# A change to a kernel

A Trainium2 kernel in Tile. Each change is traced through the code before it is run; then its result is given, and at the end why.

## The inputs

From the reference program:

~~~python
D_MODEL = 1024
BATCH = 1
SEQ = 512
DEPTH = 1
N_META = 16
BLOCK = 128
PAD = BLOCK - N_META
EPS = 1e-6
NEG = -1e30
SSD_INNER = 2 * D_MODEL
SSD_HEADDIM = 64
SSD_HEADS = SSD_INNER // SSD_HEADDIM
SSD_GROUPS = 4
SSD_HPG = SSD_HEADS // SSD_GROUPS
SSD_STATE = 128
SSD_CONV = 4
SSD_XBC = SSD_INNER + 2 * SSD_GROUPS * SSD_STATE
ATT_HEADS = 16
ATT_KV_HEADS = 2
ATT_HEADDIM = 64
ATT_GQ = ATT_HEADS // ATT_KV_HEADS
WINDOW = 128
ATT_Q = ATT_HEADS * ATT_HEADDIM
ATT_KV = ATT_KV_HEADS * ATT_HEADDIM
REL_BUCKETS = 32
REL_MAX_DIST = 128
D_FF = 2816
FFN_CONV = 3
N_BRANCH = 2
IN_WIDTHS = (SSD_INNER, SSD_XBC, SSD_HEADS, ATT_Q, ATT_KV, ATT_KV, D_MODEL, D_MODEL)
D_IN_PROJ = SSD_INNER + SSD_XBC + SSD_HEADS + ATT_Q + 2 * ATT_KV + N_BRANCH * D_MODEL
HG_HEADS = 8
HG_DIM = 128
HG_WIDTH = HG_HEADS * HG_DIM
HG_CHUNK = 32
MLA_HEADS = 8
QK_NOPE = 128
QK_ROPE = 64
QK_DIM = QK_NOPE + QK_ROPE
V_DIM = 128
Q_LORA = 3 * D_MODEL // 8
KV_LORA = D_MODEL // 4
Q_BLOCK = 128
def setup_inputs(seed=0):
    out = dict(first_inputs(seed))
    for name, value in second_inputs(seed + 1).items():
        if name != "x":
            out[name + "_2"] = value
    return out
def setup_inputs(seed=0):
    import zlib
    import numpy as np
    out = dict(_drawn_inputs(seed))
    spreads = {}
    factors = {'ssd_conv_b': 6.981,
     'attn_sinks': 8.0,
     'ffn_conv_b': 8.0,
     'norm_g_2': 5.985,
     'b_gate_2': 8.0,
     'lb_logits_2': 8.0,
     'hg_norm_g_2': 28.236,
     'q_a_g_2': 8.0,
     'kv_a_g_2': 8.0,
     'final_norm_g_2': 7.762}
    for name, (base, spread) in spreads.items():
        noise = np.random.default_rng([zlib.crc32(name.encode()), seed]).standard_normal(out[name].shape)
        drawn = base * np.exp(spread * noise) if base else spread * noise
        out[name] = __import__('jax').numpy.asarray(drawn.astype(out[name].dtype))
    for name, factor in factors.items():
        out[name] = (out[name] * factor).astype(out[name].dtype)
    return out
~~~

## The kernel

This version passes the check below. Parts that the changes do not touch are left out, as marked.

~~~python
import math
from contextlib import ExitStack
import numpy as np
import concourse.bacc as bacc
import concourse.bass as bass
import concourse.tile as tile
from concourse import mybir
from concourse._compat import with_exitstack
from concourse.bass_utils import run_bass_kernel_spmd
F32 = mybir.dt.float32
F32R = mybir.dt.float32r
BF16 = mybir.dt.bfloat16
I32 = mybir.dt.int32
U8 = mybir.dt.uint8
AF = mybir.ActivationFunctionType
ALU = mybir.AluOpType
AX = mybir.AxisListType
D = 1024
NT = 528
NO = 514
T0 = NT - NO
NX = 512
CH = 106
NCH = 5
NTP = CH * NCH
ROWS = 103
EPS = 1e-6
NEG = -1e30
NFF = 22
_PP = {}
# ... lines 31 to 38 left out
NPP = _n
_BP = {"dtb": NPP, "alog": NPP + 32, "sink": NPP + 64}
NBP = 80
class Ctx:
    pass
def split_hl(g, src, hi, lo, scale=None):
    nc = g.nc
    if scale is None:
        nc.scalar.activation(hi, src, AF.Copy)
        nc.vector.tensor_tensor(lo, src, hi.bitcast(F32), ALU.subtract)
    else:
        nc.scalar.activation(hi, src, AF.Copy, scale=scale)
        nc.vector.scalar_tensor_tensor(lo, src, scale, hi.bitcast(F32), ALU.mult, ALU.subtract)
def wload(g, src, nk=8, eng=None):
    nc = g.nc
    with g.tc.high_priority():
        raw = g.wp.tile([128, 1024], F32, name="wraw", tag="wraw", bufs=2)
        n = nk * 128
        nc.sync.dma_start(out=raw[:, :n], in_=src[:, :n])
        hi = g.wp.tile([128, 8, 128], F32R, name="whi", tag="whi", bufs=3)
        lo = g.wp.tile([128, 8, 128], F32R, name="wlo", tag="wlo", bufs=3)
        hf = hi.rearrange("p a b -> p (a b)")
        lf = lo.rearrange("p a b -> p (a b)")
# ... lines 62 to 64 left out
def gemm(g, ps, slots, rhs, c0, n):
    nc = g.nc
    last = len(slots) - 1
    for i, ((wh, wl), (uh, ul)) in enumerate(zip(slots, rhs)):
        a = uh[:, c0:c0 + n]
        b = ul[:, c0:c0 + n]
        nc.tensor.matmul(ps, wh, a, start=(i == 0), stop=False)
        nc.tensor.matmul(ps, wh, b, start=False, stop=False)
        nc.tensor.matmul(ps, wl, a, start=False, stop=(i == last))
def slots_of(units, sel=None):
    out = []
    for hi, lo in units:
        for k in range(8):
            out.append((hi[:, k, :], lo[:, k, :]))
    return out if sel is None else [out[i] for i in sel]
def rsqrt(g, x, p, n, scale, tag, eps=EPS):
    nc = g.nc
    ms = g.tiny.tile([128, 32], F32, name="rq_m", tag="rq_m", bufs=2)[:p, :n]
    u = g.tiny.tile([128, 32], F32, name="rq_u", tag="rq_u", bufs=2)[:p, :n]
    y = g.tiny.tile([128, 32], F32, name="rq_y", tag=f"rq_{tag}", bufs=2)[:p, :n]
    nc.vector.tensor_scalar(ms, x, scale, eps, ALU.mult, ALU.add)
    nc.vector.tensor_scalar(y.bitcast(I32), ms.bitcast(I32), -0.5, float(0x5F3759DF), ALU.mult, ALU.add)
    for _ in range(3):
        nc.vector.tensor_tensor(u, y, y, ALU.mult)
        nc.vector.scalar_tensor_tensor(u, u, -0.5, ms, ALU.mult, ALU.mult)
        nc.vector.scalar_tensor_tensor(y, u, 1.5, y, ALU.add, ALU.mult)
    return y
def psum(g, tag="t"):
    return g.pp.tile([128, 512], F32, name=f"ps_{tag}", tag=tag, bufs=g.psb[tag])
def bcast_rows(g, dst, y, rows, nchunk, ntok, fac=1.0, tag="t"):
    nc = g.nc
    per = 512 // rows
    for c0 in range(0, nchunk, per):
        c1 = min(nchunk, c0 + per)
        ps = psum(g, tag)
        for c in range(c0, c1):
            m = min(rows, ntok - c * rows)
            nc.tensor.matmul(ps[:, (c - c0) * rows:(c - c0) * rows + m], y[:m, c:c + 1].broadcast_to([m, 128]), g.ident[:m, :m], start=True, stop=True)
        e = min(ntok, c1 * rows)
        nc.scalar.activation(dst[:, c0 * rows:e], ps[:, :e - c0 * rows], AF.Copy, scale=fac)
class SumSq:
    def __init__(self, g, pool, rows, nchunk, ntok, tag="ssq", bufs=1, sqtag="sq", sqbufs=2):
        self.g, self.pool, self.rows, self.nchunk, self.ntok = g, pool, rows, nchunk, ntok
        self.tag, self.bufs, self.sqtag, self.sqbufs = tag, bufs, sqtag, sqbufs
        self.parts = []
    def add(self, src, scale=None):
# ... lines 111 to 116 left out
        tag, bufs = (self.sqtag, self.sqbufs) if self.parts else (self.tag, self.bufs)
        sq = self.pool.tile([128, w], F32, name="sq", tag=tag, bufs=bufs)
# ... lines 119 to 122 left out
    def sums(self, ptag="t"):
        nc = self.g.nc
        ps = psum(self.g, ptag)
        r = self.rows
        m = len(self.parts) - 1
        for i, t in enumerate(self.parts):
            for c in range(self.nchunk):
                nc.tensor.matmul(
                    ps[:r, c:c + 1], t[:, c * r:(c + 1) * r], self.g.ones[:, 0:1],
                    start=(i == 0 and c == 0), stop=(i == m and c == self.nchunk - 1))
        return ps[:r, :self.nchunk]
    def rstd(self, width, tag, ptag="t"):
        return rsqrt(self.g, self.sums(ptag), self.rows, self.nchunk, 1.0 / width, tag)
def pcol(g, name, i=0, n=1):
    return g.par[:, _PP[name] + i:_PP[name] + i + n]
def evac_mul(g, dst, ps_list, R, r0):
    o = 0
    for ps, n in ps_list:
        g.nc.vector.tensor_tensor(dst[:, o:o + n], ps[:, :n], R[:, r0 + o:r0 + o + n], ALU.mult)
        o += n
def proj(g, w, rhs, c0, halves, tag="g"):
    out = []
    sl = slots_of([w])[:len(rhs)]
    for n in halves:
        ps = psum(g, tag)
        gemm(g, ps[:, :n], sl, rhs, c0, n)
        out.append((ps, n))
        c0 += n
    return out
def scaled(g, pool, name, src, n, f):
    t = pool.tile([128, n], F32, name=name, tag=name)
    g.nc.vector.tensor_scalar(t, pcol(g, src, 0, n), f, None, ALU.mult)
    return t
H1 = (264, 264)
H2 = (258, 256)
def r3(t):
    return t.rearrange("p (c s) -> p c s", s=CH)
class Mixer:
    def __init__(self, g, mp):
        self.g, self.mp = g, mp
        self.nc = g.nc
        self.fills = []
    def fill(self, n):
        for _ in range(min(n, len(self.fills))):
            self.fills.pop(0)()
    def load(self):
        g, nc, mp = self.g, self.nc, self.mp
        self.R = mp.tile([128, NT], F32, name="R", tag="R")
        self.u = []
        with g.tc.tile_pool(name="ld", bufs=1, side="right", reuse_waits="tile") as lp:
            hs, acc = [], {}
            for k in range(8):
                h = lp.tile([128, NT], F32, name="h0", tag="h0", bufs=8)
# ... lines 176 to 180 left out
            for k, h in enumerate(hs):
                hi = mp.tile([128, NT], F32R, name=f"uh{k}", tag="uh", bufs=8)
                lo = mp.tile([128, NT], F32R, name=f"ul{k}", tag="ul", bufs=8)
# ... lines 184 to 186 left out
                sq = lp.tile([128, NT], F32, name="sq", tag=f"sq{k}")
# ... lines 188 to 203 left out
    def steps(self, wk, dp):
        g, nc = self.g, self.nc
        wd = [t.rearrange("p a b -> p (a b)") for t in self.w0]
        slots = [tuple(t[:, k * 32:k * 32 + 32] for t in wd) for k in range(8)]
        dtf = wk.tile([32, NTP], F32, name="dtf", tag="ec", bufs=2)
# ... lines 209 to 218 left out
        sm = lambda nm: wk.tile([128, NCH, 32], F32, name=nm, tag=nm, bufs=1)
# ... lines 220 to 240 left out
        ea = wk.tile([128, 32], F32, name="ea", tag="ea", bufs=1)
# ... lines 242 to 252 left out
        cst = wk.tile([32, NTP], F32, name="cst", tag="ec", bufs=2)
# ... lines 254 to 258 left out
        csd = dp.tile([32, NTP], F32, name="csd", tag="csd", bufs=1)
        nc.sync.dma_start(out=csd, in_=cst)
        self.dt, self.cs, self.dst, self.dec, self.csd = dt, cs, dst, dec, csd
    def conv_tile(self, wk, unit, ci, dest):
        g, nc = self.g, self.nc
        pl = proj(g, wload(g, g.a["w_in"][unit]), self.u, 0, H1)
        xr = wk.tile([128, 3 + NT], F32, name="xr", tag="xr", bufs=2)
        nc.gpsimd.memset(xr[:, 0:3], 0.0)
        evac_mul(g, xr[:, 3:], pl, self.R, 0)
        cv = wk.tile([128, NT], F32, name="cv", tag="cv", bufs=2)
# ... lines 269 to 275 left out
    def group_tiles(self, wk, gi):
        B = wk.tile([128, NTP], F32, name="B", tag="B", bufs=2)
        C = wk.tile([128, NTP], F32, name="C", tag="C", bufs=2)
        xs = [self.g.up.tile([128, NTP], F32, name="xs", tag="xs", bufs=8) for _ in range(4)]
        base = gi * 10
        jobs = [lambda: self.conv_tile(wk, base, 16 + gi, B), lambda: self.conv_tile(wk, base + 1, 20 + gi, C)]
        for i in range(4):
            jobs.append(lambda i=i: self.conv_tile(wk, base + 2 + i, gi * 4 + i, xs[i]))
        return (B, C, xs), jobs
    def group_start(self, wk, gi, tiles):
        g, nc = self.g, self.nc
        B, C, xs = tiles
        cbm = wk.tile([128, NTP], F32, name="cbm", tag="cbm", bufs=1)
# ... lines 289 to 297 left out
        bt = wk.tile([128, 4, 128], F32, name="bt", tag="bt", bufs=1)
# ... lines 299 to 303 left out
    def pair_a(self, wk, gi, i):
# ... lines 305 to 308 left out
        xd = wk.tile([128, NCH, 128], F32, name="xd", tag="xd", bufs=2)
# ... lines 310 to 318 left out
        xe = wk.tile([128, 4, 128], F32, name="xe", tag="xe", bufs=1)
# ... lines 320 to 323 left out
        for k in range(2):
            E = wk.tile([128, NTP], F32, name="E", tag="E", bufs=4)
# ... lines 326 to 332 left out
        ec = wk.tile([128, NTP], F32, name="ec", tag="ec", bufs=2)
# ... lines 334 to 339 left out
        S = wk.tile([128, 4, 128], F32, name="S", tag="S", bufs=2)
# ... lines 341 to 348 left out
    def pair_b(self, wk, gi, i, parts):
        g, nc = self.g, self.nc
        xd, Es, ec, S, C, x = parts
        pl = proj(g, wload(g, g.a["w_in"][gi * 10 + 6 + i]), self.u, T0, H2)
        z = wk.tile([128, NO], F32, name="z", tag="z", bufs=2)
        evac_mul(g, z, pl, self.R, T0)
        gt = wk.tile([128, NO], F32, name="gt", tag="gt", bufs=2)
# ... lines 356 to 361 left out
        y = wk.tile([128, NTP], F32, name="y", tag="y", bufs=1)
        dsk = pcol(g, "dskip", gi * 4 + i)
        for c0, c1 in ((0, 3), (3, 5)):
            yd = psum(g, "a")
            for c in range(c0, c1):
                for k in range(2):
                    nc.tensor.matmul(
                        yd[k * 64:k * 64 + 64, (c - c0) * CH:(c - c0 + 1) * CH], xd[:CH, c, k * 64:k * 64 + 64],
                        Es[k][:CH, c * CH:(c + 1) * CH], start=True, stop=True)
            cc = slice(c0 * CH, c1 * CH)
            nc.vector.scalar_tensor_tensor(y[:, cc], x[:, cc], dsk, yd[:, :(c1 - c0) * CH], ALU.mult, ALU.add)
        nc.gpsimd.tensor_tensor(y[:, CH:], y[:, CH:], ec[:, CH:], ALU.add)
# ... lines 374 to 378 left out
        hi = self.mp.tile([128, NO], F32R, name="yh", tag="yh", bufs=4)
        lo = self.mp.tile([128, NO], F32R, name="yl", tag="yl", bufs=4)
        split_hl(g, gt, hi, lo, pcol(g, "ssdn", gi * 4 + i))
        self.rhs.append((hi, lo))
    def group_end(self, wk, gi):
        g = self.g
        rg = self.ssq.rstd(2048.0, "g", "o")
        Rg = self.mp.tile([128, NO], F32, name="Rg", tag="Rg", bufs=2)
        bcast_rows(g, Rg, rg, ROWS, 5, NO, 0.5, "o")
        rhs = self.rhs
        return [lambda c2=c2: self.branch(wk, gi, c2, rhs, Rg) for c2 in range(4)]
    def branch(self, wk, gi, c2, rhs, Rg):
        g, nc = self.g, self.nc
        w = wload(g, g.a["w_ssd"][gi * 4 + c2])
        for k in range(2):
# ... lines 394 to 396 left out
            t = acc if gi == 0 else self.mp.tile([128, NO], F32, name="bt2", tag="bt2", bufs=2)
# ... lines 398 to 404 left out
    def kv_jobs(self):
        g, nc, mp = self.g, self.nc, self.mp
        base = 40
        self.kt = mp.tile([128, NT], F32, name="kt", tag="kt")
        self.vt = mp.tile([128, NT], F32, name="vt", tag="vt")
        self.qs = []
        def q(j):
            pl = proj(g, wload(g, g.a["w_in"][base + 2 + j]), self.u, T0, H2)
            t = g.up.tile([128, NTP], F32, name="q", tag="xs", bufs=8)
            o = 0
            for ps, n in pl:
                nc.vector.scalar_tensor_tensor(t[:, o:o + n], ps[:, :n], 0.125, self.R[:, T0 + o:T0 + o + n], ALU.mult, ALU.mult)
                o += n
            self.qs.append(t)
        return [
            lambda: evac_mul(g, self.kt, proj(g, wload(g, g.a["w_in"][base]), self.u, 0, H1), self.R, 0),
            lambda: evac_mul(g, self.vt, proj(g, wload(g, g.a["w_in"][base + 1]), self.u, 0, H1), self.R, 0),
        ] + [lambda j=j: q(j) for j in range(8)]
    def attention(self, wk, nfill):
        g, nc = self.g, self.nc
        kt, vt, qs = self.kt, self.vt, self.qs
        KO = (0, 144, 416, 688, 960)
        kx = wk.tile([128, 960], F32, name="kx", tag="kx")
        for b in range(4):
            t, n = (16, 128) if b == 0 else (16 + 128 * (b - 1), 256)
            nc.gpsimd.tensor_copy(kx[0:64, KO[b]:KO[b] + n], kt[0:64, t:t + n])
            nc.gpsimd.tensor_copy(kx[0:64, KO[b] + n:KO[b + 1]], kt[0:64, 0:16])
            if b:
                nc.gpsimd.tensor_copy(kx[64:128, KO[b]:KO[b] + 16], kt[64:128, 0:16])
                nc.gpsimd.tensor_copy(kx[64:128, KO[b] + 16:KO[b + 1]], kt[64:128, t:t + 256])
            else:
                nc.gpsimd.tensor_copy(kx[64:128, 0:144], kt[64:128, 0:144])
        half = (slice(0, 64), slice(64, 128))
        kh = [wk.tile([128, 960], F32R, name=f"kh{k}", tag=f"kh{k}") for k in range(2)]
        kl = wk.tile([128, 960], F32R, name="kl", tag="kl")
        for k in range(2):
            r = half[k]
            nc.scalar.activation(kh[k][r, :], kx[r, :], AF.Copy)
            nc.vector.tensor_tensor(kl[r, :], kx[r, :], kh[k][r, :].bitcast(F32), ALU.subtract)
            nc.vector.tensor_copy(kh[k][half[1 - k], :], kh[k][r, :].bitcast(F32))
        kbd = wk.tile([128, 32], F32, name="kbd", tag="kbd")
        nc.gpsimd.memset(kbd, 0.0)
        nc.gpsimd.tensor_copy(kbd[0:64, 0:16], kt[0:64, 0:16])
        nc.gpsimd.tensor_copy(kbd[64:128, 16:32], kt[64:128, 0:16])
        vtok = wk.tile([128, 4, 128], F32, name="vtok", tag="vtok")
        px = psum(g)
        for b in range(4):
            nc.tensor.transpose(px[:, b * 128:(b + 1) * 128], vt[:, 16 + b * 128:144 + b * 128], g.ident)
        nc.scalar.activation(vtok.rearrange("p a b -> p (a b)"), px, AF.Copy)
        vbd = wk.tile([128, 32], F32, name="vbd", tag="vbd")
        nc.gpsimd.memset(vbd, 0.0)
        nc.gpsimd.tensor_copy(vbd[0:64, 0:16], vt[0:64, 0:16])
        nc.gpsimd.tensor_copy(vbd[64:128, 16:32], vt[64:128, 0:16])
        vm = wk.tile([32, 128], F32, name="vm", tag="vm")
        px = psum(g)
        nc.tensor.transpose(px[:32, :128], vbd, g.ident)
        nc.scalar.activation(vm, px[:32, :128], AF.Copy)
        sink = g.par[:, _BP["sink"]:_BP["sink"] + 16]
        hb = wk.tile([2, 256], F32, name="hb", tag="hb")
        nc.sync.dma_start(out=hb, in_=g.a["bias_h"])
        ph = psum(g)
        for j in range(8):
            nc.tensor.matmul(ph[:2, j * 32:(j + 1) * 32], qs[j][:, 0:2], kbd, start=True, stop=True)
        sh = wk.tile([2, 256], F32, name="sh", tag="sh")
        nc.vector.tensor_tensor(sh, ph[:2, :256], hb, ALU.add)
        sh3 = sh.rearrange("p (h k) -> p h k", k=16)
        t1 = lambda nm: wk.tile([2, 16], F32, name=nm, tag=nm)
        mh, eh, rh = t1("mh"), t1("eh"), t1("rh")
        nc.vector.tensor_reduce(mh, sh3, axis=AX.X, op=ALU.max)
        nc.vector.tensor_tensor(mh, mh, sink[:2], ALU.max)
        nc.vector.tensor_tensor(sh3, sh3, mh.unsqueeze(2).broadcast_to([2, 16, 16]), ALU.subtract)
        nc.vector.tensor_tensor(eh, sink[:2], mh, ALU.subtract)
        nc.scalar.activation(sh, sh, AF.Exp)
        nc.scalar.activation(eh, eh, AF.Exp)
# ... lines 479 to 485 left out
        pth = wk.tile([32, 16], F32, name="pth", tag="pth")
        nc.vector.tensor_copy(pth, ph[:32, :16])
        ph = psum(g)
        for j in range(8):
            nc.tensor.matmul(ph[:, j * 2:j * 2 + 2], vm, pth[:, j * 2:j * 2 + 2], start=True, stop=True)
        halo = wk.tile([128, 16], F32, name="halo", tag="halo")
        nc.vector.tensor_copy(halo, ph[:, :16])
        def scores(j):
            q = qs[j]
            bias = wk.tile([128, 2, 272], F32, name="bias", tag="bias", bufs=2)
            bias0 = wk.tile([128, 2, 144], F32, name="bias0", tag="bias0", bufs=2)
            nc.sync.dma_start(out=bias, in_=g.a["bias"][j])
            nc.sync.dma_start(out=bias0, in_=g.a["bias0"][j])
            s = wk.tile([128, 4, 544], F32, name="s", tag="s", bufs=2)
            mx = wk.tile([128, 4, 2], F32, name="mx", tag="mx", bufs=2)
            sm = wk.tile([128, 4, 2], F32, name="sm", tag="sm", bufs=2)
            es = wk.tile([128, 4, 2], F32, name="es", tag="es", bufs=2)
            qx = []
            for k in range(2):
                t = wk.tile([128, 512], F32R, name="qx", tag=f"qx{k}", bufs=2)
                r = half[k]
                nc.scalar.activation(t[r, :], q[r, 2:NO], AF.Copy)
                nc.vector.tensor_tensor(t[half[1 - k], :], q[r, 2:NO], t[r, :].bitcast(F32), ALU.subtract)
                qx.append(t)
            lay = lambda b, k: (s[:, b, k * 272:(k + 1) * 272] if b else s[:, 0, k * 144:(k + 1) * 144])
            for b in range(4):
                for k in range(2):
                    n = 272 if b else 144
                    keys, cols = slice(KO[b], KO[b + 1]), slice(b * 128, (b + 1) * 128)
                    ps = psum(g, "a")
                    nc.tensor.matmul(ps[:, :n], qx[k][:, cols], kh[k][:, keys], start=True, stop=False)
                    nc.tensor.matmul(ps[:, :n], qx[k][half[k], cols], kl[half[k], keys], start=False, stop=True)
                    nc.vector.tensor_tensor_reduce(
                        out=lay(b, k), in0=ps[:, :n], in1=(bias if b else bias0)[:, k, :], scale=1.0,
                        scalar=sink[:, 2 * j + k:2 * j + k + 1], op0=ALU.add, op1=ALU.max, accum_out=mx[:, b, k:k + 1])
            snk = sink[:, 2 * j:2 * j + 2].unsqueeze(1).broadcast_to([128, 4, 2])
            nc.vector.tensor_tensor(es, snk, mx, ALU.subtract)
            nc.vector.tensor_scalar(mx, mx, -1.0, None, ALU.mult)
            for b in range(4):
# ... lines 525 to 533 left out
        def values(j, s):
            q = qs[j]
            ptm = wk.tile([32, 512], F32, name="ptm", tag="ptm", bufs=2)
            pm = psum(g)
            for b in range(4):
                m0 = 256 if b else 128
                nc.tensor.transpose(pm[:32, b * 128:(b + 1) * 128], s[:, b, m0:m0 + 32], g.ident)
            nc.vector.tensor_copy(ptm, pm[:32, :])
            pv = psum(g, "o")
            for b in range(4):
                pt = wk.tile([128, 2, 2, 128], F32, name="pt", tag="pt", bufs=3)
                ptf = pt.rearrange("p a b c -> p (a b c)")
                px = psum(g)
                if b:
                    for k in range(2):
                        for t in range(2):
                            c0 = k * 288 + t * 128
                            nc.tensor.transpose(px[:, (k * 2 + t) * 128:(k * 2 + t + 1) * 128], s[:, b, c0:c0 + 128], g.ident)
                    nc.scalar.activation(ptf, px, AF.Copy)
                else:
                    for k in range(2):
                        nc.tensor.transpose(px[:, k * 128:(k + 1) * 128], s[:, 0, k * 160:k * 160 + 128], g.ident)
                    nc.scalar.activation(pt[:, :, 1, :], px[:, :256].rearrange("p (a c) -> p a c", a=2), AF.Copy)
                cols = slice(b * 128, (b + 1) * 128)
                nc.tensor.matmul(pv[:, cols], vm, ptm[:, cols], start=(b == 0), stop=False)
                for k in range(2):
                    rows = slice(k * 64, k * 64 + 64)
                    if b:
                        nc.tensor.matmul(pv[rows, cols], vtok[:, b - 1, rows], pt[:, k, 0, :], start=False, stop=False)
                    nc.tensor.matmul(pv[rows, cols], vtok[:, b, rows], pt[:, k, 1, :], start=False, stop=(b == 3))
            nc.scalar.activation(q[:, 2:NO], pv, AF.Copy)
            nc.vector.tensor_copy(q[:, 0:2], halo[:, 2 * j:2 * j + 2])
        prev = scores(0)
        for j in range(8):
            nxt = scores(j + 1) if j < 7 else None
            values(j, prev)
            prev = nxt
            self.fill(nfill[j])
    def gate_tile(self, pool, s, ct, bufs, tag):
        g, nc = self.g, self.nc
        pl = proj(g, wload(g, g.a["w_in"][50 + 8 * s + ct]), self.u, T0, H2)
        t = pool.tile([128, NO], F32, name="gate", tag=tag, bufs=bufs)
        evac_mul(g, t, pl, self.R, T0)
        nc.scalar.activation(t, t, AF.Tanh, scale=0.5, bias=g.gb[:, 8 * s + ct:8 * s + ct + 1])
        return t
    def gate_jobs(self):
        g, nc = self.g, self.nc
        self.ga = []
        def ssd(ct):
            t = self.gate_tile(self.mp, 0, ct, 2, "bt2")
            nc.vector.scalar_tensor_tensor(self.acc[ct], t, 1.0, self.acc[ct], ALU.add, ALU.mult)
        def att(ct):
            tag, bufs = ("gx", 3) if ct < 3 else (("yh", "yl")[ct % 2], 4)
            self.ga.append(self.gate_tile(self.mp, 1, ct, bufs, tag))
        return [lambda ct=ct: ssd(ct) for ct in range(8)], [lambda ct=ct: att(ct) for ct in range(8)]
def first_mixer(g, h1):
    nc, tc = g.nc, g.tc
    with ExitStack() as ctx:
        mp = ctx.enter_context(tc.tile_pool(name="mix", bufs=1, side="left", reuse_waits="tile"))
        m = Mixer(g, mp)
        m.load()
        m.acc = [g.up.tile([128, NO], F32, name=f"acc{i}", tag="acc", bufs=8) for i in range(8)]
        with tc.tile_pool(name="ssd", bufs=1, side="right", reuse_waits="tile") as wk, \
                tc.tile_pool(name="ssdd", bufs=1, space=bass.MemoryType.DRAM) as dp:
# ... lines 598 to 602 left out
            for gi in range(4):
                if gi < 3:
                    nxt, jobs = m.group_tiles(wk, gi + 1)
                else:
                    nxt, jobs = None, m.kv_jobs()
                m.group_start(wk, gi, tiles)
# ... lines 609 to 625 left out
        with tc.tile_pool(name="att", bufs=1, side="right", reuse_waits="tile") as wk:
# ... lines 627 to 629 left out
        g.hp = g.ctx.enter_context(tc.tile_pool(name="h1", bufs=1, side="right", reuse_waits="tile"))
        h1 += [g.hp.tile([128, NO], F32, name=f"h1_{i}", tag=f"h1_{i}") for i in range(8)]
        with tc.tile_pool(name="atb", bufs=1, side="right", reuse_waits="tile") as hp:
            hl = []
            for j in range(8):
                hi = hp.tile([128, NO], F32R, name=f"ah{j}", tag=f"ah{j}")
                lo = hp.tile([128, NO], F32R, name=f"al{j}", tag=f"al{j}")
# ... lines 637 to 639 left out
            for ct in range(8):
# ... lines 641 to 648 left out
                hi = mp.tile([128, NT], F32R, name="mh", tag="uh", bufs=8)
                lo = mp.tile([128, NT], F32R, name="ml", tag="ul", bufs=8)
# ... lines 651 to 660 left out
def ffn(g, h1):
    nc, tc = g.nc, g.tc
    with ExitStack() as ctx:
        up = g.up
        ap = ctx.enter_context(tc.tile_pool(name="ffa", bufs=1, side="left", reuse_waits="tile"))
        wk = ctx.enter_context(tc.tile_pool(name="ffw", bufs=1, side="right", reuse_waits="tile"))
        R = up.tile([128, NO], F32, name="R2", tag="R")
        ssq = SumSq(g, wk, ROWS, 5, NO)
        u = []
        for k in range(8):
            hi = up.tile([128, NO], F32R, name=f"fh{k}", tag="xs", bufs=8)
            lo = up.tile([128, NO], F32R, name=f"fl{k}", tag="acc", bufs=8)
# ... lines 673 to 677 left out
        for f in range(NFF):
            cv = []
            for s in range(2):
                ci = s * NFF + f
                pl = proj(g, wload(g, g.a["w_ffn_in"][2 * f + s]), u, 0, H2)
                x = wk.tile([128, NO], F32, name="fx", tag="x", bufs=4)
                evac_mul(g, x, pl, R, 0)
                c = wk.tile([128, NX], F32, name="fc", tag="c", bufs=4)
# ... lines 686 to 692 left out
            hi = ap.tile([128, NX], F32R, name=f"aH{f}", tag=f"aH{f}")
            lo = ap.tile([128, NX], F32R, name=f"aL{f}", tag=f"aL{f}")
# ... lines 695 to 709 left out
def norm512(g, y, dst, fac=1.0):
    bcast_rows(g, dst, y, 128, 4, NX, fac)
class Block2:
    SIZES = {
        "y": 14, "lf": 8, "kk": 8, "ki": 2, "ko": 2, "v": 2, "q": 2, "kt": 2, "z": 2, "S": 2, "o": 2,
    }
    def __init__(self, g, h2):
        self.g, self.nc, self.h2 = g, g.nc, h2
    def t(self, tag, shape=(128, NX), dt=F32, name=None):
        return self.wk.tile(list(shape), dt, name=name or tag, tag=tag, bufs=self.SIZES.get(tag, 1))
    def proj(self, w, rhs, tag="g"):
        (ps, _), = proj(self.g, w, rhs, 0, (NX,), tag)
        return ps
    def win(self, i, tag="g"):
        return self.proj(wload(self.g, self.g.a["w_in2"][i]), self.u, tag)
    def mulR(self, dst, ps, R, fac=1.0):
        if fac == 1.0:
            self.nc.vector.tensor_tensor(dst, ps, R, ALU.mult)
        else:
            self.nc.vector.scalar_tensor_tensor(dst, ps, fac, R, ALU.mult, ALU.mult)
    def norms(self, pool):
# ... lines 731 to 734 left out
        for k in range(8):
            x = h2[k][:, 2:]
            hi = g.up.tile([128, NX], F32R, name=f"vh{k}", tag="xs", bufs=8)
            lo = g.up.tile([128, NX], F32R, name=f"vl{k}", tag="acc", bufs=8)
# ... lines 739 to 743 left out
        m = g.tiny.tile([128, 4], F32, name="m12", tag="m12")
# ... lines 745 to 748 left out
        self.R = g.up.tile([128, NX], F32, name="R3", tag="R")
        norm512(g, r12, self.R)
        return r1, r12
    def block_input(self, k):
        x = self.h2[k][:, 2:]
        self.nc.vector.scalar_tensor_tensor(x, x, pcol(self.g, "nfin", k), self.R1, ALU.mult, ALU.mult)
# ... lines 755 to 778 left out
    def hgrn_a(self, h):
# ... lines 780 to 783 left out
        ki = self.t("ki")
        nc.scalar.activation(ki, b, AF.Exp, scale=-1.0)
# ... lines 786 to 792 left out
        dec = self.wk.tile([128, 4, 4], F32, name="dec2", tag="dec2", bufs=2)
        nc.scalar.activation(dec.rearrange("p a b -> p (a b)"), b3[:, :, 31], AF.Exp)
        pd = self.wk.tile([128, 4, 5], F32, name="pd", tag="pd", bufs=2)
# ... lines 796 to 798 left out
        vf = self.t("vf")
# ... lines 800 to 824 left out
        A = self.at[h % 2]
# ... lines 826 to 834 left out
    def silu2(self, z):
        th = self.t("th")
        self.nc.scalar.activation(th, z, AF.Tanh)
        self.nc.vector.scalar_tensor_tensor(z, th, 1.0, z, ALU.add, ALU.mult)
    def hgrn_b(self, h, parts):
# ... lines 840 to 845 left out
        for c in range(3):
            nc.tensor.matmul(px[:, c * 128:(c + 1) * 128], kt[:, c, :], v[:, c, :], start=True, stop=True)
        S = self.t("S", (128, 3, 128))
        nc.vector.tensor_copy(S[:, 0, :], px[:, 0:128])
# ... lines 850 to 852 left out
        for c in range(4):
            nc.tensor.matmul(po[:, c * 128:(c + 1) * 128], A[:, c, :], v[:, c, :], start=(c == 0), stop=False)
        for c in range(1, 4):
            s = slice(c * 128, (c + 1) * 128)
            nc.tensor.matmul(po[:, s], q[:, s], S[:, c - 1, :], start=False, stop=(c == 3))
        o = self.t("o")
        ss = self.wk.tile([128, 4], F32, name="ss", tag="ss", bufs=2)
        for c in range(4):
            s = slice(c * 128, (c + 1) * 128)
            nc.scalar.activation(o[:, s], po[:, s], AF.Square, accum_out=ss[:, c:c + 1])
        r = rsqrt(g, ss, 128, 4, 1.0 / 128.0, "o")
        for c in range(4):
            s = slice(c * 128, (c + 1) * 128)
            nc.scalar.activation(o[:, s], po[:, s], AF.Copy, scale=r[:, c:c + 1])
        px = psum(g)
        for c in range(4):
            s = slice(c * 128, (c + 1) * 128)
            nc.tensor.transpose(px[:, s], o[:, s], g.ident)
        y = self.t("y")
        nc.vector.scalar_tensor_tensor(y, px, pcol(g, "hgg"), z, ALU.mult, ALU.mult)
        self.ya.append(y)
    def lora_jobs(self):
# ... lines 875 to 877 left out
        def part(name, first, i, n, gname):
            if i == 0:
                self.lat[name] = []
                self.ss = SumSq(g, self.wk, 128, 4, NX, "ssqa", 1, "ssqb", 1)
            t = self.t("lt")
            self.mulR(t, self.win(first + i), self.R)
            hi = self.t("lf", dt=F32R)
            lo = self.t("kk", dt=F32R)
            split_hl(g, t, hi, lo, pcol(g, gname, i))
            self.ss.add(t)
            self.lat[name].append((hi, lo))
            if i == n - 1:
                self.rl[name] = self.ss.rstd(128.0 * n, gname)
        def kpe():
            self.cosT, self.sinT = self.t("kk"), self.t("kk")
            nc.sync.dma_start(out=self.cosT, in_=g.a["cosT"])
            nc.sync.dma_start(out=self.sinT, in_=g.a["sinT"])
            k = self.t("lf")
            self.mulR(k, self.win(base + 2), self.R)
            self.rope(k)
            self.kpe = (self.t("R1", dt=F32R, name="kph"), self.t("lt", dt=F32R, name="kpl"))
            split_hl(g, k, *self.kpe)
            self.qx = self.t("kk", dt=F32R, name="qx")
        def norm(name):
            r = self.t("lf")
            norm512(g, self.rl[name], r)
            self.rl[name] = (self.rl[name], r)
        def gate(h):
            z = self.t("y" if h < 6 else "z")
            self.mulR(z, self.win(base + 6 + h), self.R, 0.5)
            self.silu2(z)
            self.mz[h] = z
        j = [lambda i=i: part("kv", base, i, 2, "kvag") for i in range(2)]
        j += [lambda i=i: part("q", base + 3, i, 3, "qag") for i in range(3)]
        self.gate = gate
        return j, kpe, norm
    def rope(self, x):
        g, nc = self.g, self.nc
        t = self.t("th")
        for i in range(4):
            nc.sync.dma_start(out=t[32 * i:32 * i + 32, :], in_=x[32 * (i ^ 1):32 * (i ^ 1) + 32, :])
        nc.vector.tensor_tensor(t, t, self.sinT, ALU.mult)
        nc.gpsimd.tensor_tensor(x, x, self.cosT, ALU.mult)
        nc.vector.tensor_tensor(x, x, t, ALU.add)
    def mla_v(self):
# ... lines 923 to 927 left out
        for h in range(2):
            wh, wl = (t.rearrange("p a b -> p (a b)") for t in ws[h])
            for c in range(4):
                ps = psum(g, "g")
                for i in range(2):
                    k = slice(i * 512, (i + 1) * 512)
                    xh = kv[i][0][:, c * 128:(c + 1) * 128]
                    xl = kv[i][1][:, c * 128:(c + 1) * 128]
                    nc.tensor.matmul(ps, xh, wh[:, k], start=(i == 0), stop=False)
                    nc.tensor.matmul(ps, xl, wh[:, k], start=False, stop=False)
                    nc.tensor.matmul(ps, xh, wl[:, k], start=False, stop=(i == 1))
                nc.scalar.activation(self.vt[c * 2 + h], ps, AF.Copy, scale=rk[:, c:c + 1])
    def mla_a(self, h):
        g, nc = self.g, self.nc
# ... lines 942 to 946 left out
        ps = psum(g, "g")
        gemm(g, ps, slots_of([self.wuk])[(h % 4) * 2:(h % 4) * 2 + 2], kv, 0, 512)
        self.mulR(kn, ps, Rk)
        if h % 2 == 0:
            wq = [wload(g, g.a["w_uq"][(h // 2) * 2], eng=nc.gpsimd), wload(g, g.a["w_uq"][(h // 2) * 2 + 1], 1)]
            self.ql = slots_of(wq)
            self.qpe = self.t("vf")
            ps = psum(g, "g")
            gemm(g, ps, self.ql[6:9], qa, 0, 512)
            self.mulR(self.qpe, ps, Rq)
            self.rope(self.qpe)
        qn = self.t("ko")
        ps = psum(g, "g")
# ... lines 960 to 962 left out
    def mla_split(self, h, kn, qn):
        g, nc = self.g, self.nc
        kn2 = (self.t("kh", dt=F32R), self.t("kl", dt=F32R))
        qn2 = (self.t("qh", dt=F32R), self.t("ql", dt=F32R))
        split_hl(g, kn, *kn2)
        split_hl(g, qn, *qn2)
        qx, qpe = self.qx, self.qpe
        pr = slice((h % 2) * 64, (h % 2) * 64 + 64)
        pl = slice(64 - (h % 2) * 64, 128 - (h % 2) * 64)
        nc.scalar.activation(qx[pr, :], qpe[pr, :], AF.Copy)
        nc.vector.tensor_tensor(qx[pl, :], qpe[pr, :], qx[pr, :].bitcast(F32), ALU.subtract)
        return kn2, qn2
    def mla_b(self, h, parts):
        g, nc = self.g, self.nc
        kn2, qn2 = parts
        qx, (kph, kpl) = self.qx, self.kpe
        pr = slice((h % 2) * 64, (h % 2) * 64 + 64)
        scale = 192.0 ** -0.5
        p23 = self.t("rst", (128, 3, 128), name="p23")
        pT = [self.t(f"at{h % 2}", (128, 4, 128), name="pT"), self.t("S", (128, 3, 128), name="pT1"), p23[:, 0:2, :], p23[:, 2:3, :]]
        mx = self.wk.tile([128, 4], F32, name="mx2", tag="ss", bufs=2)
        sm = self.wk.tile([128, 4], F32, name="sm2", tag="sm2", bufs=2)
        def soft(b):
            n = (b + 1) * 128
            qs = slice(b * 128, (b + 1) * 128)
            ps = psum(g, "a")
            nc.tensor.matmul(ps[:, :n], qn2[0][:, qs], kn2[0][:, :n], start=True, stop=False)
            nc.tensor.matmul(ps[:, :n], qn2[1][:, qs], kn2[0][:, :n], start=False, stop=False)
            nc.tensor.matmul(ps[:, :n], qn2[0][:, qs], kn2[1][:, :n], start=False, stop=False)
            nc.tensor.matmul(ps[:, :n], qx[:, qs], kph[:, :n], start=False, stop=False)
            nc.tensor.matmul(ps[:, :n], qx[pr, qs], kpl[pr, :n], start=False, stop=False)
            nc.tensor.matmul(ps[:, b * 128:n], g.identb, g.amask, start=False, stop=True)
            nc.vector.tensor_reduce(mx[:, b:b + 1], ps[:, :n], axis=AX.X, op=ALU.max)
            nc.vector.tensor_scalar(mx[:, b:b + 1], mx[:, b:b + 1], -scale, None, ALU.mult)
            p = self.t("o", name="p")
            nc.scalar.activation(p[:, :n], ps[:, :n], AF.Exp, scale=scale, bias=mx[:, b:b + 1], accum_out=sm[:, b:b + 1])
            nc.vector.reciprocal(sm[:, b:b + 1], sm[:, b:b + 1])
            nc.vector.tensor_scalar(p[:, :n], p[:, :n], sm[:, b:b + 1], None, ALU.mult)
            return p
        def flip(b, p):
            px = psum(g)
            for j in range(b + 1):
                nc.tensor.transpose(px[:, j * 128:(j + 1) * 128], p[:, j * 128:(j + 1) * 128], g.ident)
            for j in range(b + 1):
                nc.scalar.activation(pT[j][:, b - j, :], px[:, j * 128:(j + 1) * 128], AF.Copy)
        prev = soft(3)
        for b in (2, 1, 0):
            nxt = soft(b)
            flip(b + 1, prev)
            prev = nxt
        flip(0, prev)
        return pT
    def mla_c(self, h, pT):
        g, nc = self.g, self.nc
        if h not in self.mz:
            self.gate(h)
        z = self.mz[h]
        po = psum(g, "o")
        for j in range(4):
            nc.tensor.matmul(
                po[:, j * 128:], self.vt[2 * j + h // 4][:, (h % 4) * 128:(h % 4) * 128 + 128],
                pT[j].rearrange("p a b -> p (a b)"), start=(j == 0), stop=(j == 3))
        nc.vector.tensor_tensor(z, po, z, ALU.mult)
    def run(self, r1, r12):
        self.forgets()
        self.R1 = self.t("R1")
        norm512(self.g, r1, self.R1)
        self.ya = []
        jobs, kpe, norm = self.lora_jobs()
        prev = self.hgrn_a(0)
        for h in range(8):
            nxt = self.hgrn_a(h + 1) if h < 7 else None
            if h == 7:
                norm("kv")
                norm("q")
                kpe()
            self.hgrn_b(h, prev)
            prev = nxt
            for k in ((h,) if h < 6 else (6, 7) if h == 6 else ()):
                self.block_input(k)
            if 1 <= h < 6:
# ... lines 1044 to 1054 left out
    def output(self):
# ... lines 1056 to 1083 left out
        HN = NX // 2
        ssq = [SumSq(g, self.wk, 128, 2, HN, f"at{i}", 1, ("o", "ki")[i]) for i in range(2)]
        x = [t[:, 2:] for t in h2]
        def add(ct, ps, c0, n):
            c = slice(c0, c0 + n)
            nc.vector.tensor_tensor(x[ct][:, c], ps[:, :n], x[ct][:, c], ALU.add)
            for i in range(2):
                if c0 <= i * HN < c0 + n:
                    ssq[i].add(x[ct][:, i * HN:(i + 1) * HN])
        for ct in range(6):
            add(ct, self.proj(wload(g, g.a["w_out2"][ct]), merged), 0, NX)
        ws = [wload(g, g.a["w_out2"][ct]) for ct in (6, 7)]
        def half(ct, i):
            (ps, _), = proj(g, ws[ct - 6], merged, i * HN, (HN,))
            add(ct, ps, i * HN, HN)
# ... lines 1099 to 1121 left out
def second_consts(g, cp):
    nc = g.nc
    g.identb = cp.tile([128, 128], BF16, name="identb", tag="identb")
    nc.vector.tensor_copy(g.identb, g.ident)
    g.amask = cp.tile([128, 128], BF16, name="amask", tag="amask")
    nc.vector.tensor_tensor(g.amask, g.tri, g.ident, ALU.subtract)
    nc.vector.tensor_scalar(g.amask, g.amask, NEG, None, ALU.mult)
    g.cmask = cp.tile([128, 128], U8, name="cmask", tag="cmask")
    nc.vector.tensor_copy(g.cmask, g.tri)
    g.bg2 = scaled(g, cp, "bg2", "bg2", 16, 0.5)
    g.wfg = cp.tile([128, 8], F32, name="wfg", tag="wfg")
    nc.vector.tensor_tensor(g.wfg, pcol(g, "nfin", 0, 8), pcol(g, "ng2", 0, 8), ALU.mult)
    g.lb = cp.tile([128, 8], F32, name="lbt", tag="lbt")
    g.lb1 = cp.tile([128, 8], F32, name="lb1", tag="lb1")
    l0, l1 = pcol(g, "lb", 0, 8), pcol(g, "lb", 8, 8)
    e = cp.tile([128, 16], F32, name="lbe", tag="lbe")
# ... lines 1138 to 1145 left out
def second_block(g, h2):
    b = Block2(g, h2)
    with g.tc.tile_pool(name="b2c", bufs=1, side="right", reuse_waits="tile") as cp:
        second_consts(g, cp)
        with g.tc.tile_pool(name="b2n", bufs=1, side="right", reuse_waits="tile") as pool:
            r1, r12 = b.norms(pool)
        with g.tc.tile_pool(name="b2", bufs=1, side="right", reuse_waits="tile") as pool:
            b.wk = pool
            b.run(r1, r12)
@with_exitstack
def two_hybrid_blocks(ctx, tc, aps):
# ... lines 1157 to 1159 left out
    cp = ctx.enter_context(tc.tile_pool(name="const", bufs=1, side="left"))
    g.tiny = ctx.enter_context(tc.tile_pool(name="tiny", bufs=1, side="left"))
    g.wp = ctx.enter_context(tc.tile_pool(name="wts", bufs=1, side="left"))
    pctx = ctx.enter_context(ExitStack())
    g.pp = pctx.enter_context(tc.tile_pool(name="ps", bufs=1, space=bass.MemoryType.PSUM, reuse_waits="tile"))
    g.psb = {"g": 3, "a": 2, "t": 2, "o": 1}
    def const(name, n, q):
        t = cp.tile([128, n], F32, name=name, tag=name)
        q.dma_start(out=t, in_=aps[name])
        return t
    g.up = ctx.enter_context(tc.tile_pool(name="u", bufs=1, side="left", reuse_waits="tile"))
# ... lines 1171 to 1174 left out
    g.ones = cp.tile([128, 128], F32, name="ones", tag="ones")
# ... lines 1176 to 1180 left out
    g.pp = pctx.enter_context(tc.tile_pool(name="ps2", bufs=1, space=bass.MemoryType.PSUM, reuse_waits="tile"))
    g.psb = {"g": 2, "a": 3, "t": 2, "o": 1}
    second_block(g, h1)
def _tiles(w, cols=None):
    if cols is not None:
        w = w[:, cols]
    K, N = w.shape
    return np.ascontiguousarray(w.reshape(K // 128, 128, N // 128, 128).transpose(2, 1, 0, 3).reshape(N // 128, 128, K))
def _chan(v):
    return v.reshape(-1, 128).T
def _t5_bucket(dist):
    d = np.maximum(dist, 0)
    big = 16 + (np.log(np.maximum(d, 16).astype(np.float32) / np.float32(16)) / np.float32(math.log(8.0)) * np.float32(16)).astype(np.int32)
    return np.where(d < 16, d, np.minimum(big, 31))
def layout(inputs):
    I = {k: np.asarray(v) for k, v in inputs.items()}
# ... lines 1197 to 1203 left out
    cols = []
# ... lines 1205 to 1224 left out
    cols = [ar(1024, 2048)]
# ... lines 1226 to 1235 left out
    for pr in range(4):
# ... lines 1237 to 1247 left out
    P = np.zeros((128, NPP + NBP), f)
    def put(name, a):
        P[:, _PP[name]:_PP[name] + a.shape[1]] = a
# ... lines 1251 to 1274 left out
    def tab(dist, ok):
        t = rb[_t5_bucket(dist)]
        return np.where(ok[:, :, None], t, f(NEG)).transpose(2, 0, 1)
# ... lines 1278 to 1302 left out
def kernel(**inputs):
    nc = bacc.Bacc("TRN2", target_bir_lowering=False, num_devices=1)
    arrays, aps = {}, {}
    for name, a in layout(inputs).items():
        arrays[f"in_{name}"] = a
        aps[name] = nc.dram_tensor(f"in_{name}", a.shape, mybir.dt.from_np(a.dtype), kind="ExternalInput").ap()
    aps["out"] = nc.dram_tensor("out_0", (8, 128, NX), F32, kind="ExternalOutput").ap()
    with tile.TileContext(nc, schedule_with_timeline_sim=True) as tc:
        two_hybrid_blocks(tc, aps)
    r = run_bass_kernel_spmd(nc, [arrays], core_ids=[0])
    y = r.results[0]["out_0"]
    return np.ascontiguousarray(y.reshape(D, NX).T).reshape(1, NX, D)
~~~

## The check

Each version is built for the chip and then run in the instruction-level simulator with its race detector on. The run must end, and the outputs must be finite and agree with the reference within bounds. A version can fail by a data race, a semaphore race, a deadlock, NaN or inf, wrong values, a read of memory that it has not written, or a refusal by the build. The simulator fills memory that was never written with NaN and refuses most reads of bytes that still belong to an earlier tile. Tile gives a tile its slot at its first write; tiles of one tag take their slots in the order in which the code first writes them, while other ready work may be reordered; a deadlock over slots is found when the kernel is built.

## Change 1, to the kernel above

~~~diff
--- before.py
+++ after.py
@@ -424,7 +424,7 @@
         g, nc = self.g, self.nc
         kt, vt, qs = self.kt, self.vt, self.qs
         KO = (0, 144, 416, 688, 960)
-        kx = wk.tile([128, 960], F32, name="kx", tag="kx")
+        kx = wk.tile([128, 960], F32, name="kx", tag="s", bufs=2)
         for b in range(4):
             t, n = (16, 128) if b == 0 else (16 + 128 * (b - 1), 256)
             nc.gpsimd.tensor_copy(kx[0:64, KO[b]:KO[b] + n], kt[0:64, t:t + n])
@@ -436,12 +436,13 @@
                 nc.gpsimd.tensor_copy(kx[64:128, 0:144], kt[64:128, 0:144])
         half = (slice(0, 64), slice(64, 128))
         kh = [wk.tile([128, 960], F32R, name=f"kh{k}", tag=f"kh{k}") for k in range(2)]
-        kl = wk.tile([128, 960], F32R, name="kl", tag="kl")
+        kl = [wk.tile([128, 960], F32R, name=f"kl{k}", tag=f"kl{k}") for k in range(2)]
         for k in range(2):
-            r = half[k]
+            r, z = half[k], half[1 - k]
+            nc.gpsimd.memset(kl[k][z, :].bitcast(F32), 0.0)
             nc.scalar.activation(kh[k][r, :], kx[r, :], AF.Copy)
-            nc.vector.tensor_tensor(kl[r, :], kx[r, :], kh[k][r, :].bitcast(F32), ALU.subtract)
-            nc.vector.tensor_copy(kh[k][half[1 - k], :], kh[k][r, :].bitcast(F32))
+            nc.vector.tensor_tensor(kl[k][r, :], kx[r, :], kh[k][r, :].bitcast(F32), ALU.subtract)
+            nc.vector.tensor_copy(kh[k][z, :], kh[k][r, :].bitcast(F32))
         kbd = wk.tile([128, 32], F32, name="kbd", tag="kbd")
         nc.gpsimd.memset(kbd, 0.0)
         nc.gpsimd.tensor_copy(kbd[0:64, 0:16], kt[0:64, 0:16])
@@ -514,7 +515,7 @@
                     keys, cols = slice(KO[b], KO[b + 1]), slice(b * 128, (b + 1) * 128)
                     ps = psum(g, "a")
                     nc.tensor.matmul(ps[:, :n], qx[k][:, cols], kh[k][:, keys], start=True, stop=False)
-                    nc.tensor.matmul(ps[:, :n], qx[k][half[k], cols], kl[half[k], keys], start=False, stop=True)
+                    nc.tensor.matmul(ps[:, :n], qx[k][:, cols], kl[k][:, keys], start=False, stop=True)
                     nc.vector.tensor_tensor_reduce(
                         out=lay(b, k), in0=ps[:, :n], in1=(bias if b else bias0)[:, k, :], scale=1.0,
                         scalar=sink[:, 2 * j + k:2 * j + k + 1], op0=ALU.add, op1=ALU.max, accum_out=mx[:, b, k:k + 1])
@@ -540,6 +541,7 @@
                 nc.tensor.transpose(pm[:32, b * 128:(b + 1) * 128], s[:, b, m0:m0 + 32], g.ident)
             nc.vector.tensor_copy(ptm, pm[:32, :])
             pv = psum(g, "o")
+            nc.tensor.matmul(pv, vm, ptm, start=True, stop=False)
             for b in range(4):
                 pt = wk.tile([128, 2, 2, 128], F32, name="pt", tag="pt", bufs=3)
                 ptf = pt.rearrange("p a b c -> p (a b c)")
@@ -555,7 +557,6 @@
                         nc.tensor.transpose(px[:, k * 128:(k + 1) * 128], s[:, 0, k * 160:k * 160 + 128], g.ident)
                     nc.scalar.activation(pt[:, :, 1, :], px[:, :256].rearrange("p (a c) -> p a c", a=2), AF.Copy)
                 cols = slice(b * 128, (b + 1) * 128)
-                nc.tensor.matmul(pv[:, cols], vm, ptm[:, cols], start=(b == 0), stop=False)
                 for k in range(2):
                     rows = slice(k * 64, k * 64 + 64)
                     if b:
@@ -895,8 +896,12 @@
             k = self.t("lf")
             self.mulR(k, self.win(base + 2), self.R)
             self.rope(k)
-            self.kpe = (self.t("R1", dt=F32R, name="kph"), self.t("lt", dt=F32R, name="kpl"))
-            split_hl(g, k, *self.kpe)
+            kph = self.t("R1", dt=F32R, name="kph")
+            nc.scalar.activation(kph, k, AF.Copy)
+            kpl = self.t("lt", dt=F32R, name="kpl")
+            nc.gpsimd.memset(kpl[64:128, :].bitcast(F32), 0.0)
+            nc.vector.tensor_tensor(kpl[0:64, :], k[0:64, :], kph[0:64, :].bitcast(F32), ALU.subtract)
+            self.kpe = (kph, kpl)
             self.qx = self.t("kk", dt=F32R, name="qx")
         def norm(name):
             r = self.t("lf")
@@ -967,16 +972,17 @@
         split_hl(g, kn, *kn2)
         split_hl(g, qn, *qn2)
         qx, qpe = self.qx, self.qpe
-        pr = slice((h % 2) * 64, (h % 2) * 64 + 64)
-        pl = slice(64 - (h % 2) * 64, 128 - (h % 2) * 64)
-        nc.scalar.activation(qx[pr, :], qpe[pr, :], AF.Copy)
-        nc.vector.tensor_tensor(qx[pl, :], qpe[pr, :], qx[pr, :].bitcast(F32), ALU.subtract)
+        lo, up = slice(0, 64), slice(64, 128)
+        src = up if h % 2 else lo
+        nc.scalar.activation(qx[lo, :], qpe[src, :], AF.Copy)
+        if h % 2:
+            nc.scalar.activation(qx[up, :], qpe[up, :], AF.Copy)
+        nc.vector.tensor_tensor(qx[up, :], qpe[src, :], qx[src, :].bitcast(F32), ALU.subtract)
         return kn2, qn2
     def mla_b(self, h, parts):
         g, nc = self.g, self.nc
         kn2, qn2 = parts
         qx, (kph, kpl) = self.qx, self.kpe
-        pr = slice((h % 2) * 64, (h % 2) * 64 + 64)
         scale = 192.0 ** -0.5
         p23 = self.t("rst", (128, 3, 128), name="p23")
         pT = [self.t(f"at{h % 2}", (128, 4, 128), name="pT"), self.t("S", (128, 3, 128), name="pT1"), p23[:, 0:2, :], p23[:, 2:3, :]]
@@ -990,7 +996,7 @@
             nc.tensor.matmul(ps[:, :n], qn2[1][:, qs], kn2[0][:, :n], start=False, stop=False)
             nc.tensor.matmul(ps[:, :n], qn2[0][:, qs], kn2[1][:, :n], start=False, stop=False)
             nc.tensor.matmul(ps[:, :n], qx[:, qs], kph[:, :n], start=False, stop=False)
-            nc.tensor.matmul(ps[:, :n], qx[pr, qs], kpl[pr, :n], start=False, stop=False)
+            nc.tensor.matmul(ps[:, :n], qx[:, qs], kpl[:, :n], start=False, stop=False)
             nc.tensor.matmul(ps[:, b * 128:n], g.identb, g.amask, start=False, stop=True)
             nc.vector.tensor_reduce(mx[:, b:b + 1], ps[:, :n], axis=AX.X, op=ALU.max)
             nc.vector.tensor_scalar(mx[:, b:b + 1], mx[:, b:b + 1], -scale, None, ALU.mult)
~~~

### Trace

1. The hunks.
   - Hunk 1: `kx` moves from tag `kx` to tag `s`, bufs=2.
   - Hunk 2: `kl` becomes two [128,960] F32R tiles. Each has a gpsimd memset on half `z` and a subtract on half `r`.
   - Hunk 3: the second score matmul goes from K=64 to K=128.
   - Hunk 4: one 512-column matmul opens bank `pv` and the four 128-column ones go.
   - Hunk 5: `split_hl` for `kpe` is unrolled. `kpl` gets a real low part on rows 0:64 and zeros on 64:128.
   - Hunk 6: `qx` always holds high at 0:64 and low at 64:128.
   - Hunk 7: `pr` leaves `mla_b` and the `kpl` matmul takes K=128.

2. Slots of tag `s`. The `s` tile is 4·544·4 = 8704 B and `kx` is 960·4 = 3840 B; tiles of one tag share slots sized to the largest. First writes come as `kx`, s(0), s(1). s(0) takes the free slot, and s(1) needs `kx` released. Does any reader of `kx` depend on s(1)? The readers are `activation(kh[k][r, :], kx[r, :])` and the subtract into `kl[k][r, :]`, both for k=0,1. They need only `kt` copies and `kh`, so `kx` is released without any score and no cycle forms. All later scores follow the earlier two-slot rhythm.

3. Space in pool `att`. Tag `kx` removes 3840 B per partition and the second `kl` adds 3840 B. The `s` slots keep their size, so the total is unchanged.

4. Coverage of `kx` and `kl`. For b=0, rows 0:64 write columns 0:128 and 128:144, and rows 64:128 write 0:144. For b=1 they write 144:400 and 400:416, then 144:160 and 160:416. For b=3 they end at 960. For `kl[0]`, z=64:128 is zeroed and r=0:64 is subtracted; for `kl[1]` the halves swap. Both tiles are written on 128 rows by 960 columns before any `scores` call. The subtract has `kx[r]` and `kh[k][r]` as inputs, both from the same start partition.

5. The widened score matmul. With k=0, `t[0:64]` is high q and `t[64:128]` is low q, since `t[half[1 - k], :]` takes the subtract. Against `kl[0]` this gives high·low_k on rows 0:64 plus low·0 on 64:128. The q values are finite, so the added term is exactly 0. With k=1 the halves mirror. The sum matches the old K=64 product, N=272 at most, in one bank that `start=True` of the preceding matmul opened.

6. Is a memset through `.bitcast(F32)` a legal producer for an F32R matmul operand? GpSimd writes SBUF here, not PSUM, at start partition 0 or 64 with 4-byte alignment, and zero has the same bits in either type. The Trainium skill does not say whether a builder demands an F32R-typed writer. Printed lines give no such refusal, so this stays a residual risk and no finding.

7. Bank `pv`. `vm` is [32,128] and `ptm` is [32,512], giving a [128,512] F32 output of 2048 B, exactly one bank. `ptm` is filled by `tensor_copy(ptm, pm[:32, :])` after transposes for b=0..3 wrote columns 0:512. Per the Trainium skill's PSUM page, a first matmul with the clearing flag clears bits over the bank and the quadrants written, and later ones add. The single matmul sets all four quadrants and all columns. Then b=0 adds `vtok[:, 0]` into columns 0:128 for both row halves; b=2 adds `vtok[:, 1]` and `vtok[:, 2]` at 256:384; b=3 closes at 384:512. No second start touches this bank, because the transposes go to `px` under tag `t`. The values equal the old ones up to the order of sums.

8. Slot timing of `pv`. Tag `o` has one slot. `pv` of head j now takes it before the `px` transposes. Head j-1 released it by `activation(q[:, 2:NO], pv, AF.Copy)`, which needs nothing of head j. `pm` is released by the `ptm` copy, so `px` finds tag `t` slots. No ring of waits appears.

9. `kpe`. Are the tag orders `R1` then `lt` kept? `kph` is first written by its activation, then `kpl` by memset; earlier `split_hl` wrote hi then lo, so the order is the same. The last printed reader of the old `R1` tile is `block_input`, called for 6 and 7 at h=6, before `kpe()` at h=7. `kpl` has rows 64:128 from memset and rows 0:64 from the subtract, so all 128 rows are written.

10. Does odd h still get the right product once `kpl` is live only on rows 0:64? In the old even case `qx[0:64]` = high and `qx[64:128]` = low of the same head, both multiplied by `kph`. That needs `kph[0:64]` and `kph[64:128]` to be copies of one key. The layout lines are left out, but the old contraction has no meaning otherwise. Now any h gives high·kph_top + low·kph_bottom + high·kpl_top + low·0, which is the same three-term sum.

11. `mla_split` by hand. At h=0, src=0:64: `qx[lo]` = round(qpe[0:64]), the `if` is skipped, and `qx[up]` = qpe[0:64] − qx[0:64]. At h=1, src=64:128: `qx[lo]` = round(qpe[64:128]), `qx[up]` = the same rounding, then `qx[up]` = qpe[64:128] − `qx[up]`. The last is in place with identical input and output patterns. `tensor_tensor` has no 2-port mode per the Vector page, so the halves are not reordered. The activation from partitions 64:128 to 0:64 has separate start addresses for input and output, a one-row step in dim 0. h=7 repeats h=1. The two SBUF inputs of the subtract share start quadrant 0 or 2, so the hang condition of the Vector page does not arise.

12. Ordering of `qx` across heads. Both versions rewrite all 128 rows per head through tile accesses, so Tile orders the new activation after the old readers in `mla_b` and the in-place subtract after the second activation. The interleaving of calls in `run` is left out; the full overwrite is common to both versions.

13. Names. `pr` has no printed use left in `mla_b`; `lo`, `up` and `src` are local. The closure `scores` indexes `kl[k]` as a list. Lines 479 to 485 and 525 to 533 are left out and cannot be checked for `kl`.

14. Weighing. No printed line leads to a fault. The riskiest new access is the K=128 read of `kl[k]` and `kpl`, whose unused halves are closed by `memset(kl[k][z, :].bitcast(F32), 0.0)` and `memset(kpl[64:128, :].bitcast(F32), 0.0)`. The residual doubt is a build refusal over the F32-typed writer. The forecast is that the version will pass.

Verdict before the run: it passes the check (chance of passing: 83 in 100).

### Result

The version passed the check. It also gave the right result on a Trainium2 chip.

## Why change 1 passed

A near version deadlocked:

~~~text
DeadlockException: Deadlock detected!
Tile kpl_15124 (needed by I-15127, InstMemset from kernel.py::904) is waiting for a slot of tag 'lf' of pool 'b2' (bufs=8); all of that tag's slots are held by lf_13745, lf_13991, lf_14260, lf_14506, lf_14752, lf_15062, lf_15069, lf_15080.
Tile ps_a_15633 (needed by I-15634, InstMatmult from kernel.py::995) is waiting for a slot of tag 'a' of pool 'ps2' (bufs=3); all of that tag's slots are held by ps_a_15578, ps_a_15591, ps_a_15613.
Tile kh_15660 (needed by I-15664, InstActivation from kernel.py::47) is waiting for a slot of tag 'kh' (without tag= or offset=, a tile's tag is its name) of pool 'b2' (bufs=1); all of that tag's slots are held by kh_15510.
[cut]
~~~

From that version to this one:

~~~diff
--- before.py
+++ after.py
@@ -899,9 +899,7 @@
             kph = self.t("R1", dt=F32R, name="kph")
             nc.scalar.activation(kph, k, AF.Copy)
-            kpl = [self.t(n, dt=F32R, name="kpl") for n in ("lt", "lf")]
-            for i in range(2):
-                r, z = slice(i * 64, i * 64 + 64), slice(64 - i * 64, 128 - i * 64)
-                nc.gpsimd.memset(kpl[i][z, :].bitcast(F32), 0.0)
-                nc.vector.tensor_tensor(kpl[i][r, :], k[r, :], kph[r, :].bitcast(F32), ALU.subtract)
+            kpl = self.t("lt", dt=F32R, name="kpl")
+            nc.gpsimd.memset(kpl[64:128, :].bitcast(F32), 0.0)
+            nc.vector.tensor_tensor(kpl[0:64, :], k[0:64, :], kph[0:64, :].bitcast(F32), ALU.subtract)
             self.kpe = (kph, kpl)
             self.qx = self.t("kk", dt=F32R, name="qx")
@@ -975,8 +973,10 @@
         split_hl(g, qn, *qn2)
         qx, qpe = self.qx, self.qpe
-        pr = slice((h % 2) * 64, (h % 2) * 64 + 64)
-        pl = slice(64 - (h % 2) * 64, 128 - (h % 2) * 64)
-        nc.scalar.activation(qx[pr, :], qpe[pr, :], AF.Copy)
-        nc.vector.tensor_tensor(qx[pl, :], qpe[pr, :], qx[pr, :].bitcast(F32), ALU.subtract)
+        lo, up = slice(0, 64), slice(64, 128)
+        src = up if h % 2 else lo
+        nc.scalar.activation(qx[lo, :], qpe[src, :], AF.Copy)
+        if h % 2:
+            nc.scalar.activation(qx[up, :], qpe[up, :], AF.Copy)
+        nc.vector.tensor_tensor(qx[up, :], qpe[src, :], qx[src, :].bitcast(F32), ALU.subtract)
         return kn2, qn2
     def mla_b(self, h, parts):
@@ -997,5 +997,5 @@
             nc.tensor.matmul(ps[:, :n], qn2[0][:, qs], kn2[1][:, :n], start=False, stop=False)
             nc.tensor.matmul(ps[:, :n], qx[:, qs], kph[:, :n], start=False, stop=False)
-            nc.tensor.matmul(ps[:, :n], qx[:, qs], kpl[h % 2][:, :n], start=False, stop=False)
+            nc.tensor.matmul(ps[:, :n], qx[:, qs], kpl[:, :n], start=False, stop=False)
             nc.tensor.matmul(ps[:, b * 128:n], g.identb, g.amask, start=False, stop=True)
             nc.vector.tensor_reduce(mx[:, b:b + 1], ps[:, :n], axis=AX.X, op=ALU.max)
~~~

The easiest break was slot tag `lf`, `"lf": 8`. By `kpe()` the printed code has filled it exactly: five `hi = self.t("lf", dt=F32R)` in `part` (2 for kv, 3 for q), two `r = self.t("lf")` in `norm`, and `k = self.t("lf")`. That is 8 of 8, and the message lists eight `lf` holders.

The near version built `kpl` as `for n in ("lt", "lf")`, a ninth tile. Its first write is the memset I-15127, which the message shows waiting on `lf`. The slot of `k` cannot free, because the subtract into that same `kpl[i]` still reads `k`. The other seven are likely held by later reads in the MLA part, some of them in left-out lines. The waits on tags `a` and `kh` likely follow, since the `ps` groups read `kpl[h % 2]`.

This version has the single `kpl = self.t("lt", dt=F32R, name="kpl")`, so `lf` stays at eight. One tile suffices because `qx` now always holds high parts on 0:64 and low parts on 64:128. The zeroed rows 64:128 of `kpl` then meet only the low parts, for even and odd `h`. That a tile needs a free slot at its first write is the check's stated rule; the full tag comes from the code and the message.

The trace in hindsight. The forecast was right. Steps 9 to 11 decided it: `kpl` stays in `lt` with all 128 rows written, and the fixed `qx` layout makes one tile serve both parities. The gap is that no step counted `lf`: 5 + 2 + 1 = 8 of 8. Step 14 instead named the zeroed halves as the riskiest access, so the slot limit that broke the near version went unseen. Step 10 rested on left-out `layout` lines for the two key copies in `kph`, and step 12 on partly left-out `run`. The pass settles step 6's doubt about a memset through `.bitcast(F32)` as a writer of F32R operands for this build, and the chip run gave the right result with these memsets.

To carry over. When a change splits an operand into two padded tiles, count the live tiles of each tag it borrows at the new tile's first write, including a source tile that is read only after that write.
